# A change to a kernel

A Trainium2 kernel in raw Bass. Each change is traced through the code before it is run; then its result is given, and at the end why.

## The inputs

From the reference program:

~~~python
D_MODEL = 1024
BATCH = 1
SEQ = 256
DEPTH = 2
GRID_W = 64
CTX_LEN = 256
M_HEADS = 4
M_DQK = 128
M_DV = 256
M_CHUNK = 64
M_QK = M_HEADS * M_DQK
M_V = M_HEADS * M_DV
M_GATES = 2 * 2 * M_HEADS
A_HEADS = 8
A_KV_HEADS = 2
A_GROUP = A_HEADS // A_KV_HEADS
A_HD = 128
A_Q = A_HEADS * A_HD
A_KV = A_KV_HEADS * A_HD
Q_BLOCK = 128
ROPE_THETA = 10000.0
C_WIDTH = D_MODEL
CONV_K = 3
D_FF = 4 * D_MODEL
N_MOD = 6
EPS = 1e-6
COL_SIZES = (M_QK, M_QK, M_V, M_V, M_GATES, A_Q, A_KV, A_KV, C_WIDTH, C_WIDTH, C_WIDTH, D_MODEL, D_MODEL, D_MODEL)
IN_COLS = sum(COL_SIZES)
kernel_name = 'hybrid_mlstm_gqa_shortconv_prefix_block'
_drawn_inputs = setup_inputs
def setup_inputs(seed: int = 0) -> dict:
    key = jax.random.key(seed)
    ks = jax.random.split(key, 24)
    nrm = jax.random.normal
    f32 = jnp.float32
    ib = 0.1 * nrm(ks[8], (DEPTH, 2, 1, M_HEADS), f32)
    fb = 3.0 + jnp.linspace(0.0, 3.0, M_HEADS, dtype=f32)[None, None, None, :] + 0.1 * nrm(ks[9], (DEPTH, 2, 1, M_HEADS), f32)
    return {
        'x': nrm(ks[0], (BATCH, SEQ, D_MODEL), f32),
        'c': nrm(ks[1], (BATCH, D_MODEL), f32),
        'ctx': nrm(ks[2], (BATCH, CTX_LEN, D_MODEL), f32),
        'c_ctx': nrm(ks[3], (D_MODEL,), f32),
        'w_ada': nrm(ks[4], (DEPTH, D_MODEL, N_MOD * D_MODEL), f32) * (0.5 * D_MODEL ** -0.5),
        'b_ada': 0.02 * nrm(ks[5], (DEPTH, N_MOD * D_MODEL), f32),
        'norm1': 1.0 + 0.05 * nrm(ks[6], (DEPTH, D_MODEL), f32),
        'norm2': 1.0 + 0.05 * nrm(ks[7], (DEPTH, D_MODEL), f32),
        'w_in': nrm(ks[10], (DEPTH, D_MODEL, IN_COLS), f32) * D_MODEL ** -0.5,
        'mlstm_gate_b': jnp.concatenate([ib, fb], axis=2),
        'mlstm_norm': 1.0 + 0.05 * nrm(ks[11], (DEPTH, M_V), f32),
        'q_norm': 1.0 + 0.05 * nrm(ks[12], (DEPTH, A_HD), f32),
        'k_norm': 1.0 + 0.05 * nrm(ks[13], (DEPTH, A_HD), f32),
        'conv_w': nrm(ks[14], (DEPTH, CONV_K, C_WIDTH), f32) * CONV_K ** -0.5,
        'w_proj_m': nrm(ks[15], (DEPTH, M_V, D_MODEL), f32) * M_V ** -0.5,
        'w_proj_a': nrm(ks[16], (DEPTH, A_Q, D_MODEL), f32) * A_Q ** -0.5,
        'w_proj_c': nrm(ks[17], (DEPTH, C_WIDTH, D_MODEL), f32) * C_WIDTH ** -0.5,
        'w_out': nrm(ks[18], (DEPTH, D_MODEL, D_MODEL), f32) * D_MODEL ** -0.5,
        'w_up': nrm(ks[19], (DEPTH, D_MODEL, D_FF), f32) * D_MODEL ** -0.5,
        'w_down': nrm(ks[20], (DEPTH, D_FF, D_MODEL), f32) * D_FF ** -0.5,
        'final_norm': 1.0 + 0.05 * nrm(ks[21], (D_MODEL,), f32),
    }
def setup_inputs(seed=0):
    import zlib
    import numpy as np
    out = dict(_drawn_inputs(seed))
    spreads = {}
    factors = {'mlstm_norm': 8.0, 'q_norm': 8.0, 'k_norm': 8.0}
    for name, (base, spread) in spreads.items():
        noise = np.random.default_rng([zlib.crc32(name.encode()), seed]).standard_normal(out[name].shape)
        drawn = base * np.exp(spread * noise) if base else spread * noise
        out[name] = __import__('jax').numpy.asarray(drawn.astype(out[name].dtype))
    for name, factor in factors.items():
        out[name] = (out[name] * factor).astype(out[name].dtype)
    return out
~~~

## The kernel

This version passes the check below. Parts that the changes do not touch are left out, as marked.

~~~python
from contextlib import ExitStack
import numpy as np
import concourse.bass as bass
from concourse import mybir
F32 = mybir.dt.float32
F32R = mybir.dt.float32r
ALU = mybir.AluOpType
ACT = mybir.ActivationFunctionType
AX = mybir.AxisListType.X
P = 128
D = 1024
KT = D // P
DEPTH = 2
CTX = 256
LAT = 256
TOK = CTX + LAT
TT = TOK // P
# ... lines 18 to 22 left out
PC = 256
NB = PC // P
# ... lines 25 to 30 stand in the diff
KH = KT // 2
KP = 2
SIZES = dict(mq=512, mk=512, mv=1024, mo=1024, mg=16, aq=1024, ak=256, av=256, cu=D, cb=D, cc=D, g0=D, g1=D, g2=D)
COL, _at = {}, 0
for _n, _s in SIZES.items():
    COL[_n] = _at
    _at += _s
ROW_ADA, ROW_N1, ROW_N2, ROW_MN, ROW_CONV, ROW_QN, ROW_KN = 0, 48, 56, 64, 72, 96, 97
ROWS = 98
BACK = [1, 0, 3, 2]
def make_constants():
    ident = np.eye(P, dtype=np.float32)
    rot = np.zeros((P, P), np.float32)
# ... lines 44 to 53 left out
    ang = (pos[d // 64][:, :] * inv[d % 32][:, None]).astype(np.float32)
    sel = np.zeros((P, 4, 8), np.float32)
    for g in range(2):
# ... lines 57 to 66 stand in the diff
    elif s < CTX // P:
# ... lines 68 to 75 left out
def packed(l, d):
    at, res = 0, []
    for s in range(TT):
# ... lines 79 to 82 left out
        res.append(row)
    return res
# ... lines 85 to 123 stand in the diff
        panel("mk", l, 1)
        step("gate_exp", l)
# ... lines 126 to 133 left out
        panel("mv", l, 2)
        panel("mv", l, 3)
# ... lines 136 to 143 stand in the diff
        panel("av", l, 0)
        step("turn", l, h=MH - 1)
        stream = [("ak", 0), ("aq", 0), ("aq", 1), ("aq", 2), ("aq", 3), ("gate", 0), ("proj", 0)]
        for j, (kind, c) in enumerate(stream):
# ... lines 148 to 156 left out
        for i in range(AH + 2):
# ... lines 158 to 165 stand in the diff
                step("attend", l, h=i - 2)
# ... lines 167 to 170 left out
        for j in range(4):
            step("ysplit", l, j=j)
        for c in range(NC):
# ... lines 174 to 212 stand in the diff
        if st["k"] == "panel":
# ... lines 214 to 216 left out
    def use(st, name, bank):
        st["u"][name] = (bank, uses[bank])
# ... lines 219 to 228 stand in the diff
            use(st, "ss", 3)
# ... lines 230 to 237 stand in the diff
            use(st, "i", 2)
            use(st, "f", 3)
# ... lines 240 to 263 left out
        elif k in ("scores", "probs"):
# ... lines 265 to 272 left out
PLAN, NPANELS = make_plan()
PANELS = [st for st in PLAN if st["k"] == "panel"]
def panel_no(kind, l, c, b=0):
    return next(st["p"] for st in PANELS if (st["kind"], st["l"], st["c"], st["b"]) == (kind, l, c, b))
def trunk(nc, x, c, ctx_in, c_ctx, w_ada, b_ada, norm1, norm2, w_in, gate_b, mnorm, qnorm, knorm, conv_w,
          w_pm, w_pa, w_pc, w_out, w_up, w_down, fnorm, consts, out):
    ctx = ExitStack()
    with ctx:
        place = {}
        base = (nc.sbuf_base + 63) // 64 * 64
        def at(name, shape, dt, offset):
            return nc.alloc_sbuf_tensor_at(name, shape, dt, offset=base + offset)
        K16 = KT * TOK * 4
        o = 0
        xT = at("xT", [P, KT, TOK], F32, o); o += K16
# ... lines 288 to 290 left out
        wL = at("wL", [P, RAW, KT, PC], F32R, o - RAW * KT * PC * 4)
        wH = at("wH", [P, HIGH, KT, PC], F32R, o); o += HIGH * KT * PC * 4
        Y = o
# ... lines 294 to 299 left out
        rows["ones"] = at("ones_row", [16, TOK], F32, Y + 11 * TOK * 4)
        rows["M_run"] = at("M_run", [16, TOK], F32, Y + 14 * TOK * 4)
# ... lines 302 to 307 stand in the diff
        T = o
        vaug = at("vaug", [P, TT, MH, MV + 1], F32, T)
# ... lines 310 to 336 left out
        par_rows = [at(f"par_rows{i}", [P, P], F32, T + 30720 + 512 * i) for i in range(3)]
        o = T + 41664
# ... lines 339 to 350 stand in the diff
        gain = at("gain", [P, KT, 2], F32, o); o += 64
        amax = at("amax", [P, 4], F32, o); o += 32
# ... lines 353 to 370 stand in the diff
        wL_ready = sem("weights_rest_ready")
        panel_done = sem("panel_done")
        slot_free = [sem(f"slot_free{i}") for i in range(2)]
        full = [sem(f"bank_full{i}") for i in range(4)]
        free = [sem(f"bank_free{i}") for i in range(4)]
        s_const = sem("constants_ready")
        s_silu = sem("silu_ready")
        s_cexp = sem("c_exp_ready")
        s_xt = sem("x_turned")
        s_par = sem("params_ready")
# ... lines 381 to 390 stand in the diff
        mrs_ready = sem("h_deviation_ready")
# ... lines 392 to 397 left out
        h_ready = sem("h_ready")
        y_ready = sem("y_ready")
# ... lines 400 to 443 left out
        def halves(l):
# ... lines 445 to 453 stand in the diff
            elif kind == "proj":
                w, at_ = (w_pm, w_pa, w_pc)[b][l], 0
            elif kind == "wo":
                w, at_ = w_out[l], 0
            elif kind == "up":
                w, at_ = w_up[l], b * D
# ... lines 460 to 465 stand in the diff
        for st in PLAN:
# ... lines 467 to 503 left out
        def raw_arrived(eng, p):
            eng.wait_ge(s_raw[p % RAW], 16 * (p // RAW + 1))
        def bank(eng, u, what=None):
            b, n = u
            eng.wait_ge(full[b], n + 1)
# ... lines 509 to 514 stand in the diff
            only_latent = st["l"] == DEPTH or (st["l"] == DEPTH - 1 and st["n"] == 2)
            return slice(CTX, TOK) if only_latent else slice(0, TOK)
# ... lines 517 to 524 stand in the diff
                    else:
                        sp.wait_ge(s_par, 3)
                    sp.dma_start(w_gate[:, :, :], w_in[l].rearrange("(k p) n -> p k n", p=P)[
                        :, :, COL["mg"]:COL["mg"] + 16]).then_inc(s_wg, 16)
# ... lines 529 to 531 left out
                                         gate_b[l, dr, g].rearrange("(h a) -> h a", a=1)).then_inc(s_wg, 16)
# ... lines 533 to 538 stand in the diff
            ov = out[0].rearrange("(t p) d -> p t d", p=P)
            for tt in range(2):
                sp.wait_ge(f_ready, tt + 1)
                sp.dma_start(ov[:, tt, :], f_out[:, tt, :]).then_inc(s_out, 16)
            sp.wait_ge(s_out, 32)
        @block.tensor
        def _(pe):
            def claim(u):
                b, n = u
                if n:
                    pe.wait_ge(free[b], n)
                return pc[:, b, :]
            def filled(ins, u):
                ins.then_inc(full[u[0]], 1)
            def run_panel(st):
                p, kind, l = st["p"], st["kind"], st["l"]
                slot = p % 2
                if p >= 2:
                    pe.wait_ge(slot_free[slot], p // 2)
                hs_, ls_ = p % HIGH, p % RAW
                def split_ready(kt):
# ... lines 560 to 576 stand in the diff
                    split_ready(0)
                    split_ready(KH)
                    for tt in range(TT):
                        dst = pp[:, slot, tt // 2, (tt % 2) * PC:(tt % 2 + 1) * PC]
# ... lines 581 to 602 left out
            for st in PLAN:
# ... lines 604 to 606 left out
# ... lines 607 to 627 stand in the diff
                        last = pe.matmul(b[:, ts_], mean_d.to_broadcast([P, P]), n_sq[:, j % 2, i, ts_],
# ... lines 629 to 631 left out
# ... lines 632 to 644 stand in the diff
                    for kt in range(KT):
                        pe.wait_ge(h_ready, h_no[l, 1] + kt + 1)
                        pe.matmul(b[:, :], wgH[:, kt, :], hH[:, kt, :], start=kt == 0, stop=False)
                        pe.matmul(b[:, :], wgH[:, kt, :], hL[:, kt, :], start=False, stop=False)
# ... lines 649 to 654 stand in the diff
                        pe.matmul(b[0:8, :], sel[0:16, 2 * g, :], rows["g_rows"][:, :], start=True, stop=False)
# ... lines 656 to 794 left out
        def _(act):
            def split(st):
                p = st["p"]
                raw_arrived(act, p)
                if p >= HIGH:
                    act.wait_ge(panel_done, p - HIGH + 1)
                for a in (0, KH):
                    act.activation(wH[:, p % HIGH, a:a + KH, :], raw[:, p % RAW, a:a + KH, :], ACT.Copy).then_inc(wH_ready, 1)
            def y_high(no, src, kts, ts_):
# ... lines 804 to 815 stand in the diff
                                    (ROW_MN, mnorm[l], 8), (ROW_QN, qnorm[l], 1), (ROW_KN, knorm[l], 1)):
# ... lines 817 to 832 stand in the diff
                        split(nx)
                    kind, p, c_, b_ = st["kind"], st["p"], st["c"], st["b"]
                    slot = p % 2
# ... lines 836 to 886 left out
                    elif kind == "up":
# ... lines 888 to 892 left out
                        act.sem_inc(slot_free[slot], 1)
                        y_high(no, y_tmp[:, :, ts_], slice(2 * c_, 2 * c_ + 2), ts_)
# ... lines 895 to 903 stand in the diff
                    if j == NC - 1:
# ... lines 905 to 911 stand in the diff
                    b = bank(act, u[0])
                    t0 = 0 if j == 0 else cols(l).start // P
                    act.activation(q_sd.rearrange("p (b t) -> p b t", b=NB)[:, :, t0:TT],
                                   b[:, 0:NB * TT].rearrange("p (b t) -> p b t", b=NB)[:, :, t0:TT],
                                   ACT.Sqrt, bias=eps).then_inc(qsd_ready, 1)
# ... lines 917 to 922 stand in the diff
                        act.wait_ge(panel_done, panel_no("up", l - 1, NC - 1, 3) + 1)
# ... lines 924 to 1001 left out
                elif k == "msplit":
                    j = st["j"]
                    act.wait_ge(m_ready, (l * 3 + 2) * NC + j + 1)
                    act.wait_ge(panel_done, panel_no("gate", l, NC - 1, 2) + 1)
                    act.activation(hH[:, 2 * j:2 * j + 2, cols(l)], merged[:, 2 * j:2 * j + 2, cols(l)],
# ... lines 1007 to 1013 stand in the diff
            def split(st):
                p = st["p"]
                for i in range(2):
                    ks = slice(i * KH, i * KH + KP)
# ... lines 1018 to 1031 stand in the diff
                        split(nx)
# ... lines 1033 to 1049 left out
                elif k == "apply":
# ... lines 1051 to 1059 left out
                    for kt in (2 * j, 2 * j + 1):
                        pool.wait_ge(hH_ready, h_no[l, st["n"]] + kt + 1)
                        pool.tensor_tensor(hL[:, kt, ts_], n_h[:, kt % 4, ts_], hH[:, kt, ts_].bitcast(F32),
                                           ALU.subtract).then_inc(h_ready, 1)
                    if st["n"] == 1 and j == 0:
# ... lines 1065 to 1070 stand in the diff
                        pool.memset(rows["ones"][0:8, :], 1.0).then_inc(orow, 1)
# ... lines 1072 to 1096 left out
        def _(dve):
            count = [0]
            def link(ins):
                count[0] += 1
                ins.then_inc(dchain, 1)
                dve.wait_ge(dchain, count[0])
            def start_link(ins):
                count[0] += 1
                ins.then_inc(dchain, 1)
            def freed(ins, u):
                ins.then_inc(free[u[0]], 1)
            def split(st):
                p = st["p"]
                for i in range(2):
                    ks = slice(i * KH + KP, (i + 1) * KH)
# ... lines 1112 to 1117 stand in the diff
                if k == "start":
                    up = u["par2"]
# ... lines 1120 to 1122 left out
                    dve.tensor_copy(c2[:, :, 1], pars[2][:, 8:16]).then_inc(s_par, 1)
                    dve.wait_ge(s_par, 2)
                    dve.wait_ge(s_cexp, 1)
# ... lines 1126 to 1147 stand in the diff
                    dve.wait_ge(dchain, count[0])
                    dve.sem_inc(s_par, 1)
                elif k == "panel":
# ... lines 1151 to 1153 left out
                    kind, p, c_, b_ = st["kind"], st["p"], st["c"], st["b"]
# ... lines 1155 to 1169 stand in the diff
                        dve.tensor_copy(dst, pp[:, slot, :, :].rearrange("p b (t n) -> p (b t) n", t=2)).then_inc(done, 1)
                        dve.wait_ge(done, MH * l + c_ + 1 if kind == "mv" else l + 1)
                        dve.sem_inc(slot_free[slot], 1)
                    elif kind == "proj":
                        dve.wait_ge(panel_done, p + 1)
                        dst = merged[:, 2 * c_:2 * c_ + 2, ts_] if b_ == 0 else gs[:, :, ts_]
# ... lines 1176 to 1227 left out
                    elif kind in ("wo", "down"):
# ... lines 1229 to 1239 left out
                        i.then_inc(x_ready, 1)
# ... lines 1241 to 1247 stand in the diff
                    bias = pars[l][:, ROW_ADA + KT * m:ROW_ADA + KT * (m + 1)].unsqueeze(2).to_broadcast([P, KT, 2])
                    freed(dve.tensor_tensor(dst, b[:, 0:2 * KT].rearrange("p (k v) -> p k v", v=2), bias, ALU.add), u[0])
                    dve.wait_ge(free[u[0][0]], u[0][1] + 1)
# ... lines 1251 to 1261 left out
                elif k == "apply":
# ... lines 1263 to 1272 left out
                    for kt in (2 * st["j"], 2 * st["j"] + 1):
# ... lines 1274 to 1276 left out
                        for hs, v in hv:
                            i = dve.tensor_scalar(n_h[:, kt % 4, hs], n_t[:, kt % 2, hs], gain[:, kt, v:v + 1],
                                                  modT[:, l, sh + kt, v:v + 1], ALU.mult, ALU.add)
# ... lines 1280 to 1285 stand in the diff
                    dve.wait_ge(gr_ready, 3 * l + 1)
                    dve.sem_inc(free[u["g"][0]], 1)
                    dve.tensor_copy(rows["g_back"][:, 0:CTX], rows["g_rows"][:, CTX - 1::-1]).then_inc(gr_ready, 1)
# ... lines 1289 to 1294 stand in the diff
                    dve.wait_ge(free[u["f"][0]], u["f"][1] + 1)
                    dve.scalar_tensor_tensor(out=R["f_neg"], in0=R["f_pre"], scalar=-1.0, in1=R["f_pre"],
                                             op0=ALU.mult, op1=ALU.min).then_inc(fneg_ready, 1)
# ... lines 1298 to 1481 left out
def kernel(**inputs):
# ... lines 1483 to 1488 left out
    for name in _INS:
        a = _np.ascontiguousarray(inputs[name])
        arrays[f"in_{name}"] = a
        args.append(nc.dram_tensor(f"in_{name}", a.shape, _mybir.dt.from_np(a.dtype), kind="ExternalInput").ap())
    arrays["constants"] = make_constants()
    args.append(nc.dram_tensor("constants", (P, CONST_COLS), F32, kind="ExternalInput").ap())
    args.append(nc.dram_tensor("out", (1, LAT, D), F32, kind="ExternalOutput").ap())
    trunk(nc, *args)
    return _run(nc, [arrays], core_ids=[0]).results[0]["out"]
~~~

## The check

Each version is built for the chip and then run in the instruction-level simulator with its race detector on. The run must end, and the outputs must be finite and agree with the reference within bounds. A version can fail by a data race, a semaphore race, a deadlock, NaN or inf, wrong values, a read of memory that it has not written, or a refusal by the build. The simulator fills memory that was never written with NaN and refuses most reads of bytes that still belong to an earlier tile. The race detector takes semaphore waits and drains, with what follows from them, as order. Queue order serves between TensorE's matmuls and transposes, except in the row-tile case below; on another engine it does not order a compute instruction's write after an earlier compute instruction's read, whatever the distance. It also counts as data races, when nothing orders them, two engines on one PSUM bank and 32-partition quadrant, reads included; two matmuls from different row tiles of one tiling mode into one bank and quadrant; and two Pool instructions in which different Q7 cores both read or both write the same 16 partitions, the cores being counted from each operand's start partition. A wait on an engine's compute instruction covers its earlier compute instructions. Most reads of SBUF or PSUM bytes last written under another tensor's name are refused, padding included.

## Change 1, to the kernel above

~~~diff
--- before.py
+++ after.py
@@ -25,6 +25,10 @@
 NC = D // PC
 EPS = 1e-6
 ROPE_THETA = 10000.0
+ADAS = DEPTH * 6 * NC
+EARLY = 2 * NC
+MERGE = EARLY + 4 * NC
+BOTH = tuple(range(ADAS))
 RAW = 4
 AHEAD = 2
 HIGH = 3
@@ -57,10 +61,8 @@
         for dr in range(2):
             for h in range(MH):
                 sel[dr * 8 + g * 4 + h, g * 2 + dr, dr * 4 + h] = 1.0
-    add = np.zeros((P, 2), np.float32)
-    add[[0, 2], 0] = add[[1, 3], 1] = 1.0
-    return np.concatenate([ident, rot, np.cos(ang), np.sin(ang), sel.reshape(P, 32), add], axis=1).astype(np.float32)
-CONST_COLS = P + P + LAT + LAT + 32 + 2
+    return np.concatenate([ident, rot, np.cos(ang), np.sin(ang), sel.reshape(P, 32)], axis=1).astype(np.float32)
+CONST_COLS = P + P + LAT + LAT + 32
 def spans(l, d, s):
     if d == 0:
         out = [(P * s, TOK)]
@@ -85,39 +87,50 @@
 EPW = 1280
 def make_plan():
     plan = []
+    count = dict(panel=0, ada=0)
     owed = []
-    modulation = [(l, c) for l in range(DEPTH) for c in range(6 * NC)]
-    def settle():
-        while owed:
-            l, m = owed.pop(0)
-            step("adaturn", l, m=m)
+    def settle(now=True):
+        while owed and (now or owed[0][0] <= count["panel"]):
+            owed.pop(0)[1]()
+    def settle_one():
+        owed.pop(0)[1]()
+        if owed and owed[0][2] == "modulation":
+            owed.pop(0)[1]()
     def panel(kind, l, c, b=0):
         plan.append(dict(k="panel", kind=kind, l=l, c=c, b=b))
-        if kind != "ada":
-            settle()
+        count["panel"] += 1
+        settle(False)
     def step(k, l, **kw):
         plan.append(dict(k=k, l=l, **kw))
-    def ada(n):
+    def ada(n=1):
         for _ in range(n):
-            l, c = modulation.pop(0)
-            if c % NC == 0:
-                settle()
-            panel("ada", l, c)
-            if c % NC == NC - 1:
-                owed.append((l, c // NC))
-    def apply(l, n, fill):
+            a = count["ada"]
+            if a == ADAS:
+                return
+            count["ada"] += 1
+            step("ada", a // (6 * NC), a=a, at=count["panel"])
+            owed.append((count["panel"] + 2, lambda a=a: step("adasum", a // (6 * NC), a=a), "sum"))
+            if a % NC == NC - 1:
+                owed.append((count["panel"] + 3, lambda a=a: step("modulation", a // (6 * NC), m=a // NC % 6), "modulation"))
+    def apply(l, n):
+        settle()
         for j in range(NC):
-            if j < fill:
-                ada(1)
             step("apply", l, n=n, j=j)
     for l in range(DEPTH):
         more = l < DEPTH - 1
         if l == 0:
-            for j in range(NC):
-                step("squares", l, n=1, j=j)
-            ada(2 * NC)
+            for a in range(EARLY):
+                ada()
+                if a:
+                    settle_one()
+                if a in (1, 2):
+                    step("turn_x", l, half=a - 1)
+                elif a == 3:
+                    step("turn_params", l)
+                elif a > 3:
+                    step("squares", l, n=1, j=a - NC)
             settle()
-        apply(l, 1, 4 if l else 0)
+        apply(l, 1)
         step("gate_tok", l)
         panel("mk", l, 0)
         step("gate_sel", l)
@@ -136,8 +149,6 @@
         for h in range(MH):
             step("weigh", l, h=h)
             panel("mo", l, h)
-            if l == 0 or h % 2:
-                ada(1)
             if h:
                 step("turn", l, h=h - 1)
             step("value", l, h=h)
@@ -158,8 +169,6 @@
             if i in beside:
                 kind, c, b = beside[i]
                 panel(kind, l, c, b)
-            elif l == 0 or i != 9:
-                ada(1)
             if i == 0:
                 step("qrot", l, j=4)
             if i >= 2:
@@ -174,39 +183,46 @@
             if c:
                 panel("gate", l, c, 1)
             panel("proj", l, c, 1)
+            if l == 0:
+                ada()
         for c in range(NC):
             panel("cc", l, c)
             panel("cu", l, c)
+            if l == 0:
+                ada()
             panel("cb", l, c)
-            if l == 0 or c % 2:
-                ada(1)
+            if l == 0 and c:
+                ada()
         for c in range(NC):
             panel("gate", l, c, 2)
+            if l == 0 and c in (1, 2):
+                ada()
             if c == NC - 1:
                 for j in range(NC - 1):
                     step("msplit", l, j=j)
             panel("proj", l, c, 2)
-            if c == 0 or (l and c == 2):
-                ada(1)
+            if l == 0 and c < NC - 1:
+                ada()
         step("msplit", l, j=NC - 1)
+        settle()
         for c in range(NC):
             panel("wo", l, c)
             if c:
                 step("squares", l, n=2, j=c - 1)
         step("squares", l, n=2, j=NC - 1)
-        apply(l, 2, 4)
+        apply(l, 2)
         for g in range(FF // D):
             for c in range(NC):
                 panel("up", l, c, g)
+                ada()
             for c in range(NC):
                 panel("down", l, c, g)
-                if more and c in (0, 2):
-                    ada(1)
+                ada()
                 if g == FF // D - 1 and c:
                     step("squares", l + 1, n=1, j=c - 1)
         step("squares", l + 1, n=1, j=NC - 1)
     step("final", DEPTH)
-    assert not modulation and not owed
+    assert count["ada"] == ADAS and not owed
     p = 0
     uses = [0, 0, 0, 0]
     for st in plan:
@@ -219,10 +235,6 @@
         uses[bank] += 1
     start = dict(k="start", l=0, u={})
     use(start, "par2", 3)
-    for kt in range(KT):
-        use(start, f"x{kt}", kt % 4)
-    for i in range(DEPTH):
-        use(start, f"par{i}", i)
     for st in plan:
         k = st["k"]
         if k == "squares" and st["j"] == 0:
@@ -230,8 +242,20 @@
             norm_use = st["u"]
         elif k == "squares":
             st["u"] = norm_use
-        elif k == "adaturn":
-            use(st, 0, 2)
+        elif k == "turn_x":
+            for kt in range(KT):
+                use(st, kt, (0, 1)[kt % 2])
+        elif k == "turn_params":
+            for i in range(DEPTH):
+                use(st, i, i)
+        elif k == "adasum":
+            if st["a"] % NC == 0:
+                use(st, 0, (2, 1)[st["a"] // NC % 2])
+                sum_use = st["u"]
+            else:
+                st["u"] = sum_use
+        elif k == "modulation":
+            st["u"] = sum_use
         elif k == "gate_tok":
             use(st, "g", 1)
         elif k == "gate_sel":
@@ -302,6 +326,10 @@
         rows["M_back"] = at("M_back", [16, TOK], F32, Y + 15 * TOK * 4)
         G = o
         merged = at("merged", [P, KT, TOK], F32, o); o += K16
+        panel_bytes = KT * PC * 4
+        early = [at(f"ada_early{i}", [P, 4, KT, PC], F32, a) for i, a in enumerate((K16, Y))]
+        gaps = [at(f"ada_gap{i}", [P, KT, PC], F32, a)
+                for i, a in enumerate((G + K16 + 12352, G + K16 + 22528, G, G + panel_bytes))]
         x_in = at("x_in", [P, TT, D], F32, G)
         qk = at("qk", [P, MH, 2, TOK], F32, G)
         hM = at("hM", [P, MH, TT, MV], F32, G)
@@ -339,12 +367,10 @@
         gs = at("gs", [P, NB, TOK], F32, o); o += NB * TOK * 4
         con = at("con", [P, CONST_COLS], F32, o); o += (CONST_COLS * 4 + 31) // 32 * 32
         small = at("small", [P, 32], F32, o); o += 128
-        mean_d, mean_h, eps = small[:, 0:1], small[:, 1:2], small[:, 2:3]
+        mean_d, mean_h, eps, one = (small[:, i:i + 1] for i in range(4))
         q_sd, q_rs = small[:, 16:24], small[:, 24:32]
         pars = [at(f"pars{i}", [P, P if i < 2 else 24], F32, o + 512 * i) for i in range(3)]; o += 1120
-        ada_rows = at("ada_rows", [4, D], F32, o); o += 4 * D
-        c_win = at("c_win", [P, KT * 4 + P], F32R, o); o += 640
-        cHL = c_win[:, 0:KT * 4].rearrange("p (k n) -> p k n", n=4)
+        acc = at("acc", [P, 2, 2, PC], F32, o); o += 2 * 2 * PC * 4
         modT = at("modT", [P, 2, 48, 2], F32, o); o += 768
         c2 = at("c2", [P, KT, 2], F32, o); o += 64
         c2e = at("c2e", [P, KT, 2], F32, o); o += 64
@@ -353,18 +379,22 @@
         anb = at("anb", [P, 4], F32, o); o += 32
         asum = at("asum", [P, 4], F32, o); o += 32
         ars = at("ars", [P, 4], F32, o); o += 32
-        pairs = con[:, CONST_COLS - 2:CONST_COLS]
         ident, rot = con[:, 0:P], con[:, P:2 * P]
         ropeC, ropeS = con[:, 2 * P:2 * P + LAT], con[:, 2 * P + LAT:2 * P + 2 * LAT]
-        sel = con[:, 2 * P + 2 * LAT:CONST_COLS - 2].rearrange("p (g m) -> p g m", g=4)
+        sel = con[:, 2 * P + 2 * LAT:CONST_COLS].rearrange("p (g m) -> p g m", g=4)
         pp = ctx.enter_context(nc.psum_tensor("pp", [P, 2, NB, TOK], F32))
         pc = ctx.enter_context(nc.psum_tensor("pc", [P, 4, TOK], F32))
         def sem(name):
             return ctx.enter_context(nc.semaphore(name))
         s_small = sem("small_loaded")
         s_par_rows = sem("param_rows_loaded")
-        s_x = sem("x_loaded")
+        s_x = [sem(f"x_loaded{i}") for i in range(2)]
         s_wg = sem("gate_weights_loaded")
+        s_ada = [sem(f"ada_loaded{i}") for i in range(EARLY + len(gaps))]
+        s_tables = sem("tables_loaded")
+        accv_ready = sem("ada_sums_vector_ready")
+        accp_ready = sem("ada_sums_pool_ready")
+        acc_used = sem("ada_sums_used")
         s_raw = [sem(f"raw_loaded{i}") for i in range(RAW)]
         s_out = sem("out_stored")
         wH_ready = sem("weights_high_ready")
@@ -381,10 +411,7 @@
         x_ready = sem("x_pair_ready")
         sd_ready = sem("deviation_ready")
         rs_ready = sem("reciprocal_ready")
-        ada_copied = sem("ada_rows_copied")
         mod_ready = sem("modulation_ready")
-        s_cz = sem("c_window_zeroed")
-        cH_ready = sem("c_high_ready")
         wgz_ready = sem("gate_w_zeroed")
         qsd_ready = sem("q_deviation_ready")
         qrs_ready = sem("q_reciprocal_ready")
@@ -445,9 +472,7 @@
             return [(slice(CTX, TOK), 0)] + ([(slice(0, CTX), 1)] if l < DEPTH - 1 else [])
         def panel_source(st):
             kind, l, c, b = st["kind"], st["l"], st["c"], st["b"]
-            if kind == "ada":
-                w, at_ = w_ada[l], 0
-            elif kind in COL:
+            if kind in COL:
                 w, at_ = w_in[l], COL[kind]
             elif kind == "gate":
                 w, at_ = w_in[l], COL[f"g{b}"]
@@ -460,6 +485,37 @@
             else:
                 w, at_ = w_down[l][b * D:(b + 1) * D, :], 0
             return w.rearrange("(k p) n -> p k n", p=P)[:, :, at_ + c * PC:at_ + (c + 1) * PC]
+        where, before, after = {}, {}, {}
+        last_in = {}
+        for a in range(ADAS):
+            if a < EARLY:
+                where[a] = (early[a // 4][:, a % 4, :, :], a)
+            else:
+                i = (a - EARLY) % 2 if a < MERGE else 1 + (a - MERGE) % 3
+                where[a] = (gaps[i][:, :, :], EARLY + i)
+            before[a] = last_in.get(where[a][1])
+            last_in[where[a][1]] = a
+        loads = {}
+        for a in range(ADAS):
+            loads[a] = 16 * sum(where[q][1] == where[a][1] for q in range(a + 1))
+        ada_at = {st["a"]: st["at"] for st in PLAN if st["k"] == "ada"}
+        def ada_load_at(a):
+            if before[a] is not None:
+                free_at = ada_at[before[a]] + 6
+            elif a >= MERGE:
+                free_at = panel_no("proj", 0, NC - 1, 2) + 5
+            else:
+                free_at = panel_no("proj", 0, 0, 1) + 4
+            return min(free_at, ada_at[a] + 2)
+        sum_bank = {st["a"]: st["u"][0] for st in PLAN if st["k"] == "adasum"}
+        def sums_added(eng, a):
+            if a % NC == NC - 1:
+                b, n = sum_bank[a]
+                eng.wait_ge(full[b], n + 1)
+            else:
+                eng.wait_ge(acc_used, a + 1 - (a + 1) // NC)
+        def pool_sums(a):
+            return a + 1 - sum(q <= a for q in BOTH)
         y_no, h_no = {}, {}
         n_y = n_h_ = n_x = 0
         x_no = {}
@@ -509,6 +565,7 @@
             return pc[:, b, :]
         n_fin = KT * 2 * DEPTH
         dchain = sem("vector_chain")
+        pchain = sem("pool_chain")
         def spans_tt(l):
             return list(range(TT)) if l < DEPTH - 1 else list(range(CTX // P, TT))
         def norm_cols(st):
@@ -517,8 +574,31 @@
         block = ctx.enter_context(nc.Block())
         @block.sync
         def _(sp):
+            def load_ada(a):
+                dst, place_ = where[a]
+                l, c_ = a // (6 * NC), a % (6 * NC)
+                if before[a] is not None:
+                    sp.wait_ge(accv_ready, before[a] + 1)
+                    sp.wait_ge(accp_ready, pool_sums(before[a]))
+                elif a >= MERGE:
+                    sp.wait_ge(h_ready, h_no[0, "m", NC - 1] + 1)
+                elif a >= EARLY:
+                    sp.wait_ge(y_ready, y_no[0, "a", NC - 1] + 1)
+                sp.dma_start(dst, w_ada[l].rearrange("(k p) n -> p k n", p=P)[:, :, c_ * PC:(c_ + 1) * PC]
+                             ).then_inc(s_ada[place_], 16)
+            sp.dma_start(con[:, 0:P], consts[:, 0:P]).then_inc(s_small, 16)
+            sp.dma_start(par_rows[2][0:8, :], c.rearrange("a (r q) -> (a r) q", q=P)).then_inc(s_small, 16)
+            sp.dma_start(par_rows[2][8:16, :], c_ctx.rearrange("(r q) -> r q", q=P)).then_inc(s_small, 16)
+            sp.dma_start(par_rows[2][16:24, :], fnorm.rearrange("(r q) -> r q", q=P)).then_inc(s_small, 16)
+            for a in range(EARLY):
+                load_ada(a)
+                if a == 0:
+                    sp.dma_start(x_in[:, 0:2, :], ctx_in[0].rearrange("(t p) d -> p t d", p=P)).then_inc(s_x[0], 16)
+                if a == 1:
+                    sp.dma_start(x_in[:, 2:4, :], x[0].rearrange("(t p) d -> p t d", p=P)).then_inc(s_x[1], 16)
+            next_ada = EARLY
             for st in PLAN:
-                if st["k"] == "gate_tok":
+                if st["k"] == "panel" and (st["kind"], st["c"]) == ("mq", 0):
                     l = st["l"]
                     if l:
                         sp.wait_ge(panel_done, panel_no("down", l - 1, NC - 1, FF // D - 1) + 1)
@@ -533,6 +613,9 @@
                 if st["k"] != "panel":
                     continue
                 p = st["p"]
+                while next_ada < ADAS and ada_load_at(next_ada) <= p:
+                    load_ada(next_ada)
+                    next_ada += 1
                 if p >= RAW:
                     sp.wait_ge(panel_done, p - RAW + 1)
                 sp.dma_start(raw[:, p % RAW, :, :], panel_source(st)).then_inc(s_raw[p % RAW], 16)
@@ -560,17 +643,6 @@
                     if kt % KH == 0:
                         pe.wait_ge(wL_ready, 2 * p + kt // KH + 1)
                         pe.wait_ge(wLv_ready, 2 * p + kt // KH + 1)
-                if kind == "ada":
-                    if p == 0:
-                        pe.wait_ge(s_silu, 2)
-                    for kt in range(KT):
-                        split_ready(kt)
-                        four = c_win[:, 4 * kt:4 * kt + P]
-                        for part, at_ in ((wH, hs_), (wL, ls_)):
-                            last = pe.matmul(pp[:, slot, 0, 0:PC], four, part[:, at_, kt, :],
-                                             start=kt == 0 and part is wH, stop=kt == KT - 1 and part is wL)
-                    last.then_inc(panel_done, 1)
-                    return
                 hi, lo, ready, need = operand(st)
                 if kind in ("mv", "av"):
                     pe.wait_ge(ready, need(KT - 1))
@@ -607,21 +679,24 @@
                 elif k == "start":
                     pe.wait_ge(s_small, 64)
                     filled(pe.transpose(claim(u["par2"])[:, 0:24], par_rows[2][0:24, :], ident[0:24, 0:24]), u["par2"])
-                    pe.wait_ge(s_x, 32)
+                elif k == "turn_x":
+                    half = st["half"]
+                    pe.wait_ge(s_x[half], 16)
                     for kt in range(KT):
-                        b = claim(u[f"x{kt}"])
-                        for tt in range(TT):
-                            last = pe.transpose(b[:, tt * P:(tt + 1) * P], x_in[:, tt, kt * P:(kt + 1) * P], ident)
-                        filled(last, u[f"x{kt}"])
+                        b = claim(u[kt])
+                        for i in range(2):
+                            last = pe.transpose(b[:, i * P:(i + 1) * P], x_in[:, 2 * half + i, kt * P:(kt + 1) * P], ident)
+                        filled(last, u[kt])
+                elif k == "turn_params":
                     pe.wait_ge(s_par_rows, 16 * 7 * DEPTH)
-                    for i in range(2):
-                        b = claim(u[f"par{i}"])
-                        filled(pe.transpose(b[:, 0:ROWS], par_rows[i][0:ROWS, :], ident[0:ROWS, 0:ROWS]), u[f"par{i}"])
+                    for i in range(DEPTH):
+                        b = claim(u[i])
+                        filled(pe.transpose(b[:, 0:ROWS], par_rows[i][0:ROWS, :], ident[0:ROWS, 0:ROWS]), u[i])
                 elif k == "squares":
                     j = st["j"]
                     b = claim(u["ss"]) if j == 0 else pc[:, u["ss"][0], :]
                     if n_norm == 0 and j == 0:
-                        pe.wait_ge(s_const, 3)
+                        pe.wait_ge(s_const, 4)
                     pe.wait_ge(sq_ready, n_norm * NC + j + 1)
                     ts_ = norm_cols(st)
                     for i in range(2):
@@ -632,13 +707,21 @@
                     else:
                         filled(last, u["ss"])
                         n_norm += 1
-                elif k == "adaturn":
-                    b = claim(u[0])
-                    pe.wait_ge(ada_copied, 6 * NC * l + NC * (st["m"] + 1))
-                    for i in range(KT):
-                        last = pe.matmul(b[:, 2 * i:2 * i + 2], ada_rows[:, i * P:(i + 1) * P], pairs[0:4, :],
-                                         start=True, stop=True)
-                    filled(last, u[0])
+                elif k == "adasum":
+                    a = st["a"]
+                    b = claim(u[0]) if a % NC == 0 else pc[:, u[0][0], :]
+                    if a == 0:
+                        pe.wait_ge(s_const, 4)
+                    pe.wait_ge(accv_ready, a + 1)
+                    pe.wait_ge(accp_ready, pool_sums(a))
+                    for i in range(NB):
+                        for v in range(2):
+                            n = 2 * (NB * (a % NC) + i) + v
+                            last = pe.matmul(b[:, n:n + 1], acc[:, a % 2, v, i * P:(i + 1) * P], one, start=True, stop=True)
+                    if a % NC == NC - 1:
+                        filled(last, u[0])
+                    else:
+                        last.then_inc(acc_used, 1)
                 elif k == "gate_tok":
                     b = claim(u["g"])
                     pe.wait_ge(wg_ready, l + 1)
@@ -649,6 +732,8 @@
                         last = pe.matmul(b[:, :], wgL[:, kt, :], hH[:, kt, :], start=False, stop=kt == KT - 1)
                     filled(last, u["g"])
                 elif k == "gate_sel":
+                    if l == 0:
+                        pe.wait_ge(s_tables, 16)
                     pe.wait_ge(gr_ready, 3 * l + 3)
                     for name, g in (("i", 0), ("f", 1)):
                         b = claim(u[name])
@@ -804,12 +889,6 @@
                 act.wait_ge(yf_ready, yf_of[no] + 1)
                 act.activation(yH[:, kts, ts_], src, ACT.Copy).then_inc(yH_ready, 1)
             n_norm = n_hf = 0
-            act.dma_start(con[:, :], consts).then_inc(s_small, 16)
-            act.dma_start(par_rows[2][0:8, :], c.rearrange("a (r q) -> (a r) q", q=P)).then_inc(s_small, 16)
-            act.dma_start(par_rows[2][8:16, :], c_ctx.rearrange("(r q) -> r q", q=P)).then_inc(s_small, 16)
-            act.dma_start(par_rows[2][16:24, :], fnorm.rearrange("(r q) -> r q", q=P)).then_inc(s_small, 16)
-            act.dma_start(x_in[:, 0:2, :], ctx_in[0].rearrange("(t p) d -> p t d", p=P)).then_inc(s_x, 16)
-            act.dma_start(x_in[:, 2:4, :], x[0].rearrange("(t p) d -> p t d", p=P)).then_inc(s_x, 16)
             for l in range(DEPTH):
                 pr_ = par_rows[l]
                 for row, src, n in ((ROW_ADA, b_ada[l], 48), (ROW_N1, norm1[l], 8), (ROW_N2, norm2[l], 8),
@@ -817,16 +896,20 @@
                     act.dma_start(pr_[row:row + n, :], src.rearrange("(r q) -> r q", q=P)).then_inc(s_par_rows, 16)
                 act.dma_start(pr_[ROW_CONV:ROW_CONV + 24, :],
                               conv_w[l].rearrange("k (r q) -> (k r) q", q=P)).then_inc(s_par_rows, 16)
+            act.dma_start(con[:, P:CONST_COLS], consts[:, P:CONST_COLS]).then_inc(s_tables, 16)
             for st in PLAN:
                 k, l, u = st["k"], st["l"], st["u"]
                 if k == "start":
                     act.wait_ge(s_par, 2)
                     act.activation(c2e[:, :, :], c2[:, :, :], ACT.Exp, scale=-1.0).then_inc(s_cexp, 1)
-                    act.wait_ge(s_silu, 1)
-                    act.wait_ge(s_cz, 1)
-                    act.activation(cHL[:, :, 0:2], c2[:, :, :], ACT.Copy).then_inc(cH_ready, 1)
-                    for p in range(AHEAD):
-                        split(PANELS[p])
+                elif k == "turn_x":
+                    half = st["half"]
+                    for kt in range(KT):
+                        b = bank(act, u[kt])
+                        act.activation(xT[:, kt, half * LAT:(half + 1) * LAT], b[:, 0:LAT], ACT.Copy).then_inc(free[u[kt][0]], 1)
+                    for kt in (KT - 2, KT - 1):
+                        act.wait_ge(free[u[kt][0]], u[kt][1] + 1)
+                    act.sem_inc(s_xt, 1)
                 elif k == "panel":
                     nx = next_panel(st)
                     if nx:
@@ -895,9 +978,12 @@
                 elif k == "squares":
                     j, ts_ = st["j"], norm_cols(st)
                     if l == 0 and st["n"] == 1:
-                        act.wait_ge(s_xt, KT)
+                        act.wait_ge(s_xt, 2)
                     else:
                         act.wait_ge(x_ready, x_needed(st))
+                    if l == 0 and st["n"] == 2 and j == 0:
+                        act.wait_ge(accv_ready, MERGE)
+                        act.wait_ge(accp_ready, pool_sums(MERGE - 1))
                     if n_norm or j >= 2:
                         act.wait_ge(sq_used, n_norm * (NC - 1) + max(j - 1, 0))
                     act.activation(n_sq[:, j % 2, :, ts_], xT[:, 2 * j:2 * j + 2, ts_], ACT.Square).then_inc(sq_ready, 1)
@@ -905,7 +991,7 @@
                         n_norm += 1
                         b = bank(act, u["ss"])
                         if n_norm == 1:
-                            act.wait_ge(s_const, 3)
+                            act.wait_ge(s_const, 4)
                         act.activation(n_r[:, ts_], b[:, ts_], ACT.Sqrt, bias=eps).then_inc(sd_ready, 1)
                 elif k == "qss":
                     j = st["j"]
@@ -917,6 +1003,9 @@
                 elif k == "apply":
                     ts_ = slice(0, TOK) if not (l == DEPTH - 1 and st["n"] == 2) else cols(l)
                     j = st["j"]
+                    if l == 0 and st["n"] == 1 and j == 0:
+                        for p in range(AHEAD):
+                            split(PANELS[p])
                     if j == 0 and st["n"] == 2:
                         act.wait_ge(panel_done, panel_no("wo", l, NC - 1) + 1)
                     elif j == 0 and l:
@@ -1007,7 +1096,8 @@
                                    ACT.Copy).then_inc(hH_ready, 1)
         @block.gpsimd
         def _(pool):
-            pool.memset(c_win[:, :].bitcast(F32), 0.0).then_inc(s_cz, 1)
+            links = [0]
+            pool.memset(one, 1.0).then_inc(s_const, 1)
             pool.memset(mean_d, 1.0 / D).then_inc(s_const, 1)
             pool.memset(mean_h, 1.0 / AHD).then_inc(s_const, 1)
             pool.memset(eps, EPS).then_inc(s_const, 1)
@@ -1018,14 +1108,33 @@
                     pool.wait_ge(wH_ready, 2 * p + i + 1)
                     pool.tensor_tensor(wL[:, p % RAW, ks, :], raw[:, p % RAW, ks, :], wH[:, p % HIGH, ks, :].bitcast(F32),
                                        ALU.subtract).then_inc(wL_ready, 1)
+            def sums(a, v):
+                w, place_ = where[a]
+                if a == 0:
+                    pool.wait_ge(s_silu, 1)
+                pool.wait_ge(s_ada[place_], loads[a])
+                if a >= 2:
+                    sums_added(pool, a - 2)
+                to = acc[:, a % 2, v, :]
+                for kt in range(KT):
+                    cv = c2[:, kt, v:v + 1]
+                    if kt == 0:
+                        i = pool.tensor_scalar(to, w[:, kt, :], cv, None, ALU.mult)
+                    else:
+                        i = pool.scalar_tensor_tensor(out=to, in0=w[:, kt, :], scalar=cv, in1=to, op0=ALU.mult, op1=ALU.add)
+                    if kt < KT - 1:
+                        links[0] += 1
+                        i.then_inc(pchain, 1)
+                        pool.wait_ge(pchain, links[0])
+                return i
             def y_rest(no, src, kts, ts_):
                 pool.wait_ge(yH_ready, no + 1)
                 pool.tensor_tensor(yL[:, kts, ts_], src, yH[:, kts, ts_].bitcast(F32), ALU.subtract).then_inc(y_ready, 1)
             for st in PLAN:
                 k, l, u = st["k"], st["l"], st["u"]
-                if k == "start":
-                    for p in range(AHEAD):
-                        split(PANELS[p])
+                if k == "ada":
+                    if st["a"] not in BOTH:
+                        sums(st["a"], 1).then_inc(accp_ready, 1)
                 elif k == "panel":
                     nx = next_panel(st)
                     if nx:
@@ -1065,6 +1174,9 @@
                         pool.wait_ge(wgH_ready, l + 1)
                         pool.tensor_tensor(wgL[:, :, 0:16], w_gate[:, :, :], wgH[:, :, 0:16].bitcast(F32),
                                            ALU.subtract).then_inc(wg_ready, 1)
+                    if l == 0 and st["n"] == 1 and j == NC - 1:
+                        for p in range(AHEAD):
+                            split(PANELS[p])
                     if st["n"] == 1 and j == NC - 1:
                         pool.wait_ge(h_ready, h_no[l, 1] + KT)
                         pool.memset(vaug[:, :, :, MV:MV + 1], 1.0).then_inc(vones, 1)
@@ -1112,6 +1224,23 @@
                     dve.wait_ge(wH_ready, 2 * p + i + 1)
                     dve.tensor_tensor(wL[:, p % RAW, ks, :], raw[:, p % RAW, ks, :], wH[:, p % HIGH, ks, :].bitcast(F32),
                                       ALU.subtract).then_inc(wLv_ready, 1)
+            def sums(a, v):
+                w, place_ = where[a]
+                if a == 0:
+                    dve.wait_ge(s_silu, 1)
+                dve.wait_ge(s_ada[place_], loads[a])
+                if a >= 2:
+                    sums_added(dve, a - 2)
+                to = acc[:, a % 2, v, :]
+                for kt in range(KT):
+                    cv = c2[:, kt, v:v + 1]
+                    if kt == 0:
+                        i = dve.tensor_scalar(to, w[:, kt, :], cv, None, ALU.mult)
+                    else:
+                        i = dve.scalar_tensor_tensor(out=to, in0=w[:, kt, :], scalar=cv, in1=to, op0=ALU.mult, op1=ALU.add)
+                    if kt < KT - 1:
+                        link(i)
+                return i
             n_norm = 0
             for st in PLAN:
                 k, l, u = st["k"], st["l"], st["u"]
@@ -1126,22 +1255,19 @@
                     link(dve.tensor_scalar(c2e[:, :, :], c2e[:, :, :], 1.0, None, ALU.add))
                     link(dve.reciprocal(c2e[:, :, :], c2e[:, :, :]))
                     dve.tensor_tensor(c2[:, :, :], c2[:, :, :], c2e[:, :, :], ALU.mult).then_inc(s_silu, 1)
-                    dve.wait_ge(cH_ready, 1)
-                    dve.tensor_tensor(cHL[:, :, 2:4], c2[:, :, :], cHL[:, :, 0:2].bitcast(F32),
-                                      ALU.subtract).then_inc(s_silu, 1)
-                    for p in range(AHEAD):
-                        split(PANELS[p])
-                    for kt in range(KT):
-                        b = bank(dve, u[f"x{kt}"])
-                        freed(dve.tensor_copy(xT[:, kt, :], b[:, :]), u[f"x{kt}"])
-                    for kt in range(KT - 4, KT):
-                        dve.wait_ge(free[u[f"x{kt}"][0]], u[f"x{kt}"][1] + 1)
-                    dve.sem_inc(s_xt, KT)
+                elif k == "ada":
+                    a = st["a"]
+                    i = sums(a, 0)
+                    if a in BOTH:
+                        start_link(i)
+                        i = sums(a, 1)
+                    i.then_inc(accv_ready, 1)
+                elif k == "turn_params":
                     for i in range(DEPTH):
-                        up = u[f"par{i}"]
+                        up = u[i]
                         freed(dve.tensor_copy(pars[i][:, 0:ROWS], bank(dve, up)[:, 0:ROWS]), up)
                     for i in range(DEPTH):
-                        dve.wait_ge(free[u[f"par{i}"][0]], u[f"par{i}"][1] + 1)
+                        dve.wait_ge(free[u[i][0]], u[i][1] + 1)
                     for i in range(DEPTH):
                         v = pars[i][:, ROW_MN:ROW_MN + 8]
                         start_link(dve.tensor_scalar(v, v, 0.5, None, ALU.mult))
@@ -1155,15 +1281,7 @@
                     slot = p % 2
                     ts_ = cols(l)
                     src = pp[:, slot, :, ts_]
-                    if kind == "ada":
-                        dve.wait_ge(panel_done, p + 1)
-                        i = c_ % NC
-                        if i == 0 and l + c_:
-                            dve.wait_ge(mod_ready, 6 * l + c_ // NC)
-                        dve.tensor_copy(ada_rows[:, i * PC:(i + 1) * PC], pp[0:4, slot, 0, 0:PC]).then_inc(ada_copied, 1)
-                        dve.wait_ge(ada_copied, 6 * NC * l + c_ + 1)
-                        dve.sem_inc(slot_free[slot], 1)
-                    elif kind in ("mv", "av"):
+                    if kind in ("mv", "av"):
                         dve.wait_ge(panel_done, p + 1)
                         dst = vaug[:, :, c_, 0:MV] if kind == "mv" else v_a[:, :, :]
                         done = mv_ready if kind == "mv" else av_ready
@@ -1241,7 +1359,7 @@
                         dve.wait_ge(dchain, count[0])
                         dve.wait_ge(x_ready, n + 1)
                         dve.sem_inc(slot_free[slot], 1)
-                elif k == "adaturn":
+                elif k == "modulation":
                     m = st["m"]
                     b = bank(dve, u[0])
                     dst = modT[:, l, KT * m:KT * (m + 1), :]
@@ -1280,6 +1398,9 @@
                             if (hs, v) != hv[-1]:
                                 start_link(i)
                         i.then_inc(hf_ready, 1)
+                    if l == 0 and n == 1 and st["j"] == NC - 1:
+                        for p in range(AHEAD):
+                            split(PANELS[p])
                 elif k == "gate_tok":
                     b = bank(dve, u["g"])
                     dve.tensor_copy(rows["g_rows"][:, :], b[0:16, :]).then_inc(gr_ready, 1)
@@ -1289,6 +1410,8 @@
                     dve.tensor_copy(rows["g_back"][:, CTX:TOK], rows["g_rows"][:, TOK - 1:CTX - 1:-1]).then_inc(gr_ready, 1)
                 elif k == "gate_sel":
                     R = {n: t[0:8, :] for n, t in rows.items()}
+                    if l == 0:
+                        dve.wait_ge(s_tables, 16)
                     dve.wait_ge(s_wg, 80 * (l + 1))
                     b = bank(dve, u["f"])
                     freed(dve.tensor_scalar(R["f_pre"], b[0:8, :], gb[0:8, 1:2], None, ALU.add), u["f"])
~~~

### Trace

**Step 1. Diff in order.**
- Constants: ADAS = 48, EARLY = 8, MERGE = 24, BOTH = all 48. The `add` columns leave `con`, so CONST_COLS = 800.
- Plan: "ada" panels become steps `ada`, `adasum`, `modulation`. `turn_x` and `turn_params` leave `start`.
- Banks: `turn_x` uses 0/1, `turn_params` 0/1, sums alternate 2/1.
- SBUF: `early` (at K16 and Y), four `gaps`, `acc`, `one`; `ada_rows` and `c_win` go.
- Semaphores: `s_x[2]`, `s_ada[12]`, `s_tables`, `accv_ready`, `accp_ready`, `acc_used`, `pchain` are new.
- SP: weight loads, and the `w_gate` load moves to panel ("mq", 0).
- PE, ACT, Pool, DVE: new branches; first splits move into `apply`; `s_const` counts to 4.

**Step 2. Plan, early part.** At a=0, `owed` is [sum0]. a=1 adds sum1 and pops sum0. a=3 leaves [sum3, mod0]; a=4 pops sum3, then mod0. a=7 pops sum6, and `settle()` takes sum7 and mod1. `turn_params` follows ada3, so mod0 reads written `pars`.

**Step 3. Plan, later part.** Layer 0 adds 4 after proj 1, 4+3 in the convolution loop and 2+3 in the last gate loop: 16, ending at 24 = MERGE. `settle()` precedes `wo`, so modulations 2 to 5 exist in time. The up/down loops offer 32 calls; 24 are used and the rest return at `a == ADAS`. The assert holds.

**Step 4. Can an open sum group block its own bank?** A group holds bank 2 or 1 from its first sum to its modulation. Early steps between use banks 0, 1 and 3: the bank 2 group spans `turn_x` and `turn_params`, and the bank 1 group opens with sum4, after `turn_params`. Later groups open after the attention loop, with only `squares` on bank 3 between. `gate_tok` and `gate_sel` come after `settle()`. Modulation precedes the next group's first sum in FIFO order, so `sum_use` is right.

**Step 5. acc double buffer.** DVE at a ≥ 2 waits on sum a−2. For q=0 the count is 1; q=2 gives 3; q=4 gives 5−1=4, and the non-last sums among 0..4 are four. For q=3 it waits `full[b]`, which `filled` raises. Dense case: ada at panel count n, n+1, n+2; sum for the first is due at n+2 and is settled inside `panel`, before the third ada. DVE therefore never waits on a later plan step.

**Step 6. Sum arithmetic.** `tensor_scalar` starts at kt=0 and seven `scalar_tensor_tensor` follow, each linked on `dchain`. The v=0 tail is only `start_link`, but v=1 writes other bytes, and `accv_ready` on the last instruction covers the earlier ones. PE writes column n = 2(2(a%4)+i)+v, range 0..15, matching `"p (k v) -> p k v"`. Each matmul is start and stop: the Trainium skill says that `first_mm` clears bits, not data, so neighbouring finished columns survive. Operands are both F32, in SBUF, one output column.

**Step 7. accp_ready is never raised; does a wait hang?** `pool_sums(a)` = a+1−(a+1) = 0, so every wait is for 0. Pool's branch is skipped by `not in BOTH`.

**Step 8. start and turn_x.** `s_small` gets four DMAs, 64, as PE waits. PE transposes two 128-column blocks per bank under `s_x[half]` ≥ 16. ACT copies to `xT` and raises `free`. It waits kt 6 and 7 (both banks) before `s_xt`; two halves give 2, as `squares` waits. DVE used to write `xT`; it now reads what ACT wrote, but through the deviation ACT computes after `s_xt`. The parameter count 16·7·2 = 224 matches six loads plus conv per layer.

**Step 9. Tables.** `con[:, P:]` arrives apart under `s_tables`. `sel` is read at `gate_sel`, where PE and DVE wait 16. `rot` and rope come later in the plan. Any other engine's reader lies in unprinted lines, downstream of these.

**Step 10. early buffers.** Each is 4·8192 = 32768 bytes. One at K16 lies behind `xT`, where the `apply` outputs are placed by the look of it; one covers Y to Y+32768. Among the writers to come are ACT's `hH`, Pool's `hL` and `ones`. They follow `hf_ready` from DVE, which comes after ada7 on DVE; a wait covers its earlier reads. Some owners of these bytes are in left-out lines.

**Step 11. gaps.** a=8 and 9 wait `y_ready` for the last attention split. a=24 goes to gap1 after 23 (`accv_ready` ≥ 24). a=25 and 26 go to G and G+8192, and with `before` None they wait the last `msplit`, Pool's final read of `merged`. Norm buffers may share gap0: ACT's `accv_ready` ≥ MERGE at `squares` n=2 is before its write, and DVE's normalisation follows ACT's deviation. Whether something in up/down uses gap1's bytes is in unprinted allocations.

**Step 12. SP deadlock?** Load a is issued no later than raw panel `ada_at[a]+2`. For a ≥ `EARLY`, DVE reaches ada a after splitting panels to `ada_at[a]+1`, whose loads precede it on SP where load a goes out at that latest place. Waits on `before[a]` concern earlier plan steps. a=24: ada23 at n, then gate, proj, four `wo`, up at n+6; load at n+6, and SP has issued through n+5.

**Step 13. Moved w_gate load.** `gate_tok` on PE precedes mk 0 and needs `wg_ready`. SP now issues mk 0 and mk 1 raw first; with RAW = 4 these do not need panel mk 0 done. SP would block only if mq 0 stood five or more panels after mk 0; its place is in left-out lines, just after `gate_exp`. `s_par` ≥ 3 comes from `turn_params`.

**Step 14. First splits.** ACT splits panels 0 and 1 at apply j=0; Pool and DVE at j=3. Raw loads need no panel done, and PE needs them only after `gate_tok`. DVE's test uses `n`, whose assignment in `apply` is in unprinted lines. `c_win`'s waits (`s_cz`, `cH_ready`, `s_silu` 2) go with all their users.

**Step 15. Space.** Out: 4096+640 bytes and 32 of `con`; in: 4096. The total shrinks.

**Step 16. Forecast.** No printed line yields a fault. The riskiest new access is the reuse of gap and early bytes, with the early bytes behind `hf_ready` and the gap bytes behind waits such as `act.wait_ge(accv_ready, MERGE)` and those on `before[a]`. The remaining risk is an unseen owner of those bytes, or mq 0's position. A pass is expected.

Verdict before the run: it passes the check (chance of passing: 77 in 100).

### Result

The version passed the check.

## Why change 1 passed

A near version was refused by the build:

~~~text
ValueError: I-15317: Engine Pool is invalid for TensorScalarPtr instruction. Must be DVE. A scalar_tensor_tensor runs only on the Vector engine (DVE), and the compiler refuses the program. Use nc.vector.scalar_tensor_tensor
  line 1614, in kernel: trunk(nc, *args)
  line 1094, in trunk: @block.gpsimd
  line 1134, in _: sums(st["a"], 1).then_inc(accp_ready, 1)
  line 1121, in sums: i = pool.scalar_tensor_tensor(out=to, in0=w[:, kt, :], scalar=cv, in1=to, op0=ALU.mult, op1=ALU.add)
~~~

From that version to this one (the hunks that bear on the fault; 7 others are left out):

~~~diff
--- before.py
+++ after.py
@@ -28,6 +28,6 @@
 ADAS = DEPTH * 6 * NC
 EARLY = 2 * NC
-MERGE = EARLY + 3 * NC
-BOTH = (2, 5)
+MERGE = EARLY + 4 * NC
+BOTH = tuple(range(ADAS))
 RAW = 4
 AHEAD = 2
~~~

It could most easily have broken at the build, in Pool's weighted sums. Pool's `sums` still contains `pool.scalar_tensor_tensor(out=to, in0=w[:, kt, :], scalar=cv, ...)`, and the near version's message says that such an instruction "runs only on the Vector engine (DVE)". The rule comes from that message.

The line that keeps this version right is `BOTH = tuple(range(ADAS))`, with the guard `if st["a"] not in BOTH:` on Pool. All 48 indices are in `BOTH`, so Pool's `sums` is never called and the illegal instruction is never emitted. In the near version `BOTH = (2, 5)`, so a=0 already took Pool's branch, and the message names that call, `sums(st["a"], 1).then_inc(accp_ready, 1)`.

Both halves now run on DVE: `i = sums(a, 0)`, then `i = sums(a, 1)`, then `accv_ready`. The waits on `accp_ready` follow the same constant: `pool_sums(a)` is a+1 less the members of `BOTH` up to a, which is 0, so no wait hangs on a semaphore that nobody raises.

The near version stopped at the build, so its run says nothing about the printed `MERGE` line or the 7 hunks left out, nor about the rest of the change, such as the bank alternation, the moved `w_gate` load and the `s_tables` waits.

The trace in hindsight. The forecast was right. Step 7 decided it, reading that Pool's branch is "skipped by `not in BOTH`" and that `pool_sums` is 0. It asked only about a hang, however; no step asked whether Pool may execute `scalar_tensor_tensor`, the rule that the near version broke.

Step 6 is false in "seven `scalar_tensor_tensor` follow, each linked on `dchain`": `if kt < KT - 1` links kt 0 to 6, the `tensor_scalar` and six of the seven. The v=1 tail carries `accv_ready` instead.

Steps 9, 10, 11, 13 and 14 rested partly on left-out lines: other readers of the tables, owners of the early and gap bytes, the place of `mq` 0, and `n` in `apply`. The pass settles these for the checker's run, not for the chip.

To carry over. When a change moves sums between Pool and DVE, check that the receiving engine accepts each instruction that is really emitted, and that the constant guarding the call also sets the counts waited for on that engine's semaphore.
